# A change to a kernel

A Trainium2 kernel in Tile. Each change is traced through the code before it is run; then its result is given, and at the end why.

## The inputs

From the reference program:

~~~python
D_MODEL = 1024
BATCH = 1
SEQ = 256
DEPTH = 1
D_MIX = D_MODEL
D_LRU = D_MIX // 2
D_ATTN = D_MIX - D_LRU
N_LRU_BLOCKS = 8
LRU_BLOCK = D_LRU // N_LRU_BLOCKS
CONV_WIDTH = 4
LRU_C = 8.0
N_HEADS = 8
HEAD_DIM = D_ATTN // N_HEADS
MOBA_BLOCK = 256
MOBA_TOPK = 3
Q_CHUNK = 32
REL_BUCKETS = 32
REL_MAX_DIST = 128
N_GROUPS = 4
EXPERTS_PER_GROUP = 8
N_EXPERTS = N_GROUPS * EXPERTS_PER_GROUP
EXPERT_TOPK = 2
D_EXPERT = 256
MOE_ROWS = 128
LN_EPS = 1e-5
DEEPNORM_ALPHA = (2.0 * DEPTH) ** 0.25
DEEPNORM_BETA = (8.0 * DEPTH) ** -0.25
N_MOD = 6
D_IN_PROJ = 2 * D_LRU + 3 * D_ATTN
kernel_name = 'hymba_rglru_moba_hmoe_deepnorm_layer'
~~~

The reference program's inputs, by name, type and shape:

~~~text
x: float32 [1, 256, 1024]
c: float32 [1, 1024]
w_ada: float32 [1, 1024, 6144]
b_ada: float32 [1, 6144]
w_in: float32 [1, 1024, 2560]
conv_w: float32 [1, 4, 512]
conv_b: float32 [1, 512]
w_gate_a: float32 [1, 8, 64, 64]
b_gate_a: float32 [1, 8, 64]
w_gate_x: float32 [1, 8, 64, 64]
b_gate_x: float32 [1, 8, 64]
lru_lambda: float32 [1, 512]
rel_bias: float32 [32, 8]
norm_lru_g: float32 [1, 512]
norm_attn_g: float32 [1, 512]
w_out: float32 [1, 1024, 1024]
ln1_g: float32 [1, 1024]
ln1_b: float32 [1, 1024]
w_router_group: float32 [1, 1024, 4]
b_router_group: float32 [1, 4]
w_router_expert: float32 [1, 1024, 32]
b_router_expert: float32 [1, 32]
w1: float32 [1, 32, 1024, 256]
w3: float32 [1, 32, 1024, 256]
w2: float32 [1, 32, 256, 1024]
ln2_g: float32 [1, 1024]
ln2_b: float32 [1, 1024]
~~~

## The kernel

This version passes the check below. Parts that the changes do not touch are left out, as marked.

~~~python
import math
from contextlib import ExitStack
import numpy as np
import concourse.bass as bass
import concourse.tile as tile
from concourse import mybir
from concourse._compat import with_exitstack
F32 = mybir.dt.float32
F32R = mybir.dt.float32r
BF = mybir.dt.bfloat16
I32 = mybir.dt.int32
U32 = mybir.dt.uint32
AF = mybir.ActivationFunctionType
OP = mybir.AluOpType
AX = mybir.AxisListType
PSUM = bass.MemoryType.PSUM
DRAM = bass.MemoryType.DRAM
S, D = 256, 1024
H, DH = 8, 64
NE, DE = 32, 256
KD = D // 128
# ... lines 22 to 30 left out
NU = 1 + U128 + U64 + U32N
class Pack:
    def __init__(self):
        self.cols, self.at, self.n = [], {}, 0
    def put(self, name, a):
        a = np.asarray(a)
        b = np.zeros((128, a.shape[1]), np.float32)
        b[:a.shape[0]] = a
        self.at[name] = (self.n, a.shape[1])
        self.n += a.shape[1]
        self.cols.append(b)
# ... lines 42 to 48 stand in the diff
    bucket = np.where(n < half, n, np.minimum(big, NB - 1))
    oh = np.zeros((NB + 1, 384))
    oh[bucket, np.arange(384)] = rel >= 0
    oh[NB] = rel < 0
    return oh
# ... lines 54 to 60 stand in the diff
    k.put("seg", np.tile(np.concatenate([(e > 0)] * 3), (128, 1)))
    k.put("p", p[:, None])
def pack_inputs(i):
    a = Pack()
    a.put("c", i["c"].reshape(128, KD))
    a.put("ident", np.eye(128))
    a.put("bcol", i["b_ada"].reshape(48, 128).T)
    p = np.arange(128)
    a.put("iota", np.tile(p, (128, 1)))
    a.put("slot", p[:, None] + 128 * np.arange(NU)[None, :])
    a.put("ubase", np.tile(128 * np.arange(NU), (128, 1)))
# ... lines 72 to 77 stand in the diff
    a.put("par", np.concatenate(par, 0).T)
    b = Pack()
    shape_constants(b)
    wr = np.concatenate([i["w_router_expert"][0], i["w_router_group"][0]], 1)
    b.put("wr", wr.reshape(128, -1))
    b.put("br", np.concatenate([i["b_router_expert"], i["b_router_group"]], 1))
    wg = np.zeros((128, 4, 2, 128), np.float32)
    for g, name in ((0, "w_gate_a"), (1, "w_gate_x")):
        w = i[name][0].reshape(4, 2, 64, 64)
        for s in range(2):
            wg[s * 64:(s + 1) * 64, :, g, s * 64:(s + 1) * 64] = w[:, s].transpose(1, 0, 2)
    wg = np.ascontiguousarray(wg.reshape(128, -1))
    ln = np.concatenate([i["ln1_g"], i["ln1_b"], i["ln2_g"], i["ln2_b"]], 0)
    rb = np.concatenate([i["rel_bias"], np.full((1, H), NEG, np.float32)], 0)
    rb = np.ascontiguousarray(np.concatenate([buckets(), rb], 1).astype(np.float32))
    return a, b, wg, rb, np.ascontiguousarray(ln)
PAR = {"cw": 0, "cb": 16, "ba": 20, "bx": 24, "lam": 28, "gl": 32, "ga": 36}
def arrays_of(inputs):
    i = {k: np.asarray(v) for k, v in inputs.items()}
    a, b, wg, rb, ln = pack_inputs(i)
    r = {k: np.ascontiguousarray(i[k]) for k in ("x", "w_ada", "w_in", "w_out", "w1", "w3", "w2")}
    r["b_ada"] = np.ascontiguousarray(i["b_ada"].reshape(12, 512))
    r["pack_a"], r["pack_b"], r["w_gate"], r["rb"], r["ln"] = a.array(), b.array(), wg, rb, ln
    return r, a.at, b.at
@with_exitstack
def layer(ctx: ExitStack, tc: tile.TileContext, at_a, at_b, x, w_ada, b_ada, w_in, w_out, w1, w3, w2,
          pack_a, pack_b, w_gate, rb, ln, out, dbg=None):
    nc = tc.nc
    te, ve, se, ge, sy = nc.tensor, nc.vector, nc.scalar, nc.gpsimd, nc.sync
# ... lines 107 to 110 left out
    cst = ctx.enter_context(tc.tile_pool(name="cst", bufs=1))
# ... lines 112 to 114 left out
    psa = psc.enter_context(tc.tile_pool(name="psa", bufs=1, space=PSUM, reuse_waits="tile"))
    psp = psc.enter_context(tc.tile_pool(name="psp", bufs=3, space=PSUM, reuse_waits="tile"))
    psx_ = ctx.enter_context(ExitStack())
    psx = psx_.enter_context(tc.tile_pool(name="psx", bufs=4, space=PSUM, side="right", reuse_waits="tile"))
    chain = ctx.enter_context(ExitStack())
    tmp = chain.enter_context(tc.tile_pool(name="tmp", bufs=2, side="right", reuse_waits="tile"))
    ch = chain.enter_context(tc.tile_pool(name="ch", bufs=1, side="right", reuse_waits="tile"))
    mox = ctx.enter_context(tc.tile_pool(name="mox", bufs=1))
    front = ctx.enter_context(ExitStack())
    misc = front.enter_context(tc.tile_pool(name="mis", bufs=1, reuse_waits="tile")).tile([128, 4096], F32, name="misc")
    early = ctx.enter_context(ExitStack())
    split_pool = early.enter_context(tc.tile_pool(name="spl", bufs=1, reuse_waits="tile"))
    ul = split_pool.tile([128, 2, KD, 256], F32R, name="ul")
    arena = cst.tile([128, 28672], F32, name="arena")
    X = arena[:, 20480:28672]
    def slot(i):
        return arena[:, i * 4096:(i + 1) * 4096]
    def t4(i):
        return X[:, 4096 + i * 1024:4096 + (i + 1) * 1024].rearrange("p (a b) -> p a b", a=4)
    turn = [0]
    def bank(pool=None):
        turn[0] += 1
        return (pool or (psx, psp)[turn[0] % 2]).tile([128, 512], F32, name="b")
    def abank():
        return psa.tile([128, 512], F32, name="a")
    xt = ch.tile([128, 2, D], F32, name="xt")
# ... lines 141 to 147 stand in the diff
    def K(name, rows=128):
        o, w = at_b[name]
        return pkb[:rows, o:o + w]
    def P(name, m, n=1):
        o = at_a["par"][0] + PAR[name] + m
        return pka[:, o:o + n]
    ada = w_ada[0].rearrange("(p k) n -> p k n", k=KD)
    win = w_in[0].rearrange("(k p) n -> p k n", p=128)
    wov = w_out[0].rearrange("(k p) n -> p k n", p=128)
    def load(s, src):
        n, w = src.shape[1:]
        t = (slot(s) if isinstance(s, int) else s).rearrange("p (k n) -> p k n", k=n)
        for h in range(2):
            q = slice(h * n // 2, (h + 1) * n // 2)
            sy.dma_start(t[:, q], src[:, q])
        return t
    def load_vec(v, q, s):
        return load(s, ada[:, 4 * q:4 * q + 4, v * D:(v + 1) * D])
    def load_ada(g, q, s):
        return load(s, ada[:, 2 * q:2 * q + 2, g * 2048:(g + 1) * 2048])
    def load_win(j, s):
        return load(s, win[:, :, j * 512:(j + 1) * 512])
    def load_wo(j, s):
        return load(s, wov[:, 4 * j:4 * j + 4])
    se.dma_start(pka, pack_a)
    rbt = misc[:NB + 1, 3072:3464]
# ... lines 174 to 176 left out
    AD, W = {}, {}
# ... lines 178 to 183 left out
    ident = A("ident")
    negh = cst.tile([128, 2], F32, name="negh")
    ve.memset(negh, -0.5)
    ones32 = ch.tile([128, 32], F32, name="ones32")
    ve.memset(ones32, 1.0)
# ... lines 189 to 192 left out
    onesf = ch.tile([128, 128], F32, name="onesf")
    ge.memset(onesf, 1.0)
    oneb = ch.tile([128, 128], BF, name="oneb")
    ge.memset(oneb, 1.0)
    def rstd_of(dst, var):
        ve.tensor_scalar(dst, var, EPS, None, op0=OP.add)
        ge.tensor_tensor(dst, dst, negh[:, :dst.shape[1]], op=OP.pow)
    def stats(src):
        st = tmp.tile([128, 2, 6], F32, name="bst")
        mv = tmp.tile([128, 2], F32, name="bmv", bufs=4)
        rs = tmp.tile([128, 1], F32, name="brs", bufs=4)
        for h in range(2):
            ve.bn_stats(st[:, h], src[h] if isinstance(src, (list, tuple)) else src[:, h * 512:(h + 1) * 512])
        ve.bn_aggr(mv, st)
        rstd_of(rs, mv[:, 1:2])
        return mv, rs
    sil = ch.tile([128, KD], F32, name="sil")
    se.activation(sil, A("c"), AF.Tanh, scale=0.5)
    ve.tensor_scalar(sil, sil, 0.5, 0.5, op0=OP.mult, op1=OP.add)
    ve.tensor_mul(sil, sil, A("c"))
# ... lines 213 to 220 stand in the diff
    nx = ch.tile([128, 2, D], F32, name="nx")
    nxT = [bank(psx) for _ in range(4)]
    for i in range(2):
        mv, rs = stats(xt[:, i])
        ve.tensor_scalar(nx[:, i], xt[:, i], mv[:, 0:1], rs, op0=OP.subtract, op1=OP.mult)
        for k in range(KD):
            te.transpose(nxT[k // 2][:, (k % 2) * 256 + i * 128:(k % 2) * 256 + i * 128 + 128],
                         nx[:, i, k * 128:(k + 1) * 128], ident)
    nT = X[:, 6144:8192].rearrange("p (k t) -> p k t", k=KD)
    for b in range(4):
        q = slice(2 * b, 2 * b + 2)
        n = nxT[b].rearrange("p (k t) -> p k t", k=2)
        se.activation(ul[:, 0, q], n, AF.Copy)
        ve.tensor_copy(nT[:, q], n)
        ve.tensor_sub(ul[:, 1, q], n, ul[:, 0, q])
# ... lines 236 to 242 stand in the diff
    lam = P("lam", 0, 4)
    a_, w_, s_, q_, acc_, r_ = [sp[:, i] for i in range(6)]
    ve.tensor_scalar(a_, lam, -1.0, None, op0=OP.mult)
    ve.tensor_tensor(a_, a_, lam, op=OP.max)
    se.activation(w_, a_, AF.Exp, scale=-1.0)
    ge.tensor_scalar(s_, w_, 2.0, None, op0=OP.add)
    ve.reciprocal(s_, s_)
    ge.tensor_mul(s_, s_, w_)
    ge.tensor_mul(q_, s_, s_)
    ge.memset(acc_, 1.0 / 19)
    for n in range(8, -1, -1):
        ge.tensor_mul(acc_, acc_, q_)
        ge.tensor_scalar(acc_, acc_, 1.0 / (2 * n + 1), None, op0=OP.add)
    ge.tensor_mul(acc_, acc_, s_)
    ve.tensor_scalar(r_, lam, -1.0, 0.0, op0=OP.mult, op1=OP.max)
    ge.tensor_scalar(acc_, acc_, 2.0, None, op0=OP.mult)
    ge.tensor_add(r_, r_, acc_)
    cs = ch.tile([128, 2, 4], F32, name="cs")
    ge.tensor_scalar(cs[:, 0], r_, -0.5 * LRU_C, None, op0=OP.mult)
    ge.tensor_scalar(cs[:, 1], r_, 0.5 * LRU_C, None, op0=OP.mult)
    def vec_cols(v):
        pa = abank()
        for k in range(KD):
            for j in range(4):
                te.matmul(pa[32 * j:32 * j + 32, 0:256], cd[:, k], V1[v, k // 4][:, k % 4, j * 256:(j + 1) * 256],
                          start=(k == 0), stop=(k == KD - 1), skip_group_check=True, tile_position=(0, 32 * j))
        r = tmp.tile([128, 256], F32, name="row", bufs=1)
# ... lines 270 to 278 left out
    def rows_of(w, scale=None):
        units.extend((w, k, scale) for k in range(KD))
    def ahead(n):
        while len(split) < min(n, len(units)):
            w, k, scale = units[len(split)]
# ... lines 284 to 287 left out
            else:
                se.activation(t[:, 0], w[:, k], AF.Copy, scale=scale[:, k:k + 1])
                ve.scalar_tensor_tensor(t[:, 1], w[:, k], scale[:, k:k + 1], t[:, 0], op0=OP.mult, op1=OP.subtract)
            split.append(t)
    def half(bs, m):
        return bs[m // 2][:, (m % 2) * 256:(m % 2) * 256 + 256]
    parts3 = ((0, 0), (0, 1), (1, 0))
    def proj_T(u, pool, after=None):
        bs = [bank(pool) for _ in range(2)]
        for k in range(KD):
            ahead(u + k + 4)
            t = split[u + k]
            for m in range(4):
                for a, b in parts3:
                    te.matmul(half(bs, m), t[:, a, m * 128:(m + 1) * 128], ul[:, b, k], start=(k + m % 2 + a + b == 0),
                              stop=(k == KD - 1 and a == 1), skip_group_check=True)
            if after:
                after(k)
        return bs
    rows_of(W["x"], mod1[:, 1])
    px = proj_T(0, psp)
    W["y"] = load_win(1, 0)
    sy.dma_start(pkb, pack_b)
    rows_of(W["y"])
    p = vec_cols(0)
# ... lines 313 to 319 stand in the diff
    ve.tensor_copy(shd, mod1[:, 0, :, None].to_broadcast([128, KD, 32]))
    def u_part(k):
        se.activation(ul[:, 0, k], nT[:, k], AF.Identity, scale=mod1[:, 1, k:k + 1], bias=mod1[:, 0, k:k + 1])
        (ge if k % 2 else ve).tensor_scalar(nT[:, k], nT[:, k], mod1[:, 1, k:k + 1], mod1[:, 0, k:k + 1], op0=OP.mult,
                                            op1=OP.add)
        ve.tensor_sub(ul[:, 1, k], nT[:, k], ul[:, 0, k])
    u_part(0)
    u_part(1)
    pb = bank(psx)
    for k in range(KD):
        j = k % 4
# ... lines 331 to 340 stand in the diff
        se.activation(xl[:, m], half(px, m), AF.Identity, bias=xb[:, m:m + 1])
    def conv(m):
        se.activation(xc[:, m], xl[:, m], AF.Identity, scale=P("cw", 12 + m), bias=P("cb", m))
        for j in range(1, 4):
            ve.scalar_tensor_tensor(xc[:, m, j:], xl[:, m, :S - j], P("cw", (3 - j) * 4 + m), xc[:, m, j:],
                                    op0=OP.mult, op1=OP.add)
    def after_y(k):
        if k < 6:
            u_part(k + 2)
        if k == 0:
            se.activation(rowx, pb, AF.Copy)
        elif k == 2:
            pb2 = bank(psp)
            for j in range(4):
                te.matmul(pb2[:, j:j + 1], rowx[:, j * 128:(j + 1) * 128], inv32, start=True, stop=True)
            ve.tensor_copy(xb, pb2[:, 0:4])
        elif k < 7 and k > 2:
            shift(k - 3)
        if k > 4:
            conv(k - 5)
    rows_of(W["q"])
    py = proj_T(8, psx, after_y)
    W["v"] = load_win(4, 0)
    gy = nx[:, 1].rearrange("p (m t) -> p m t", m=4)
    for b in range(2):
# ... lines 366 to 384 stand in the diff
        eid = ch.tile([128, NS], F32, name="eid")
        for j in range(NS):
            ve.scalar_tensor_tensor(row, rank, float(RS + j), K("e"), op0=OP.is_equal, op1=OP.mult, accum_out=eid[:, j:j + 1])
        ve.tensor_scalar(eos, eid, 128.0, None, op0=OP.mult)
    stat = ch.tile([128, NE], F32, name="stat")
# ... lines 390 to 408 stand in the diff
    av, tv = t4(0), tha
    a2 = t4(1)
    hs = t4(1)
# ... lines 412 to 417 stand in the diff
                for g in range(2):
                    if m % 2 == 0:
                        pg[g].append(bank(psx))
                    te.matmul(half(pg[g], m), wg[:, m, g], xc[:, m], start=True, stop=True)
            for m in range(4):
                se.activation(tha[:, m], half(pg[0], m), AF.Tanh, scale=0.5, bias=hb[:, m:m + 1])
                se.activation(thx[:, m], half(pg[1], m), AF.Tanh, scale=0.5, bias=hb[:, 4 + m:5 + m])
        elif k == 5:
            for m in range(4):
                se.activation(av[:, m], tha[:, m], AF.Exp, scale=cs[:, 0, m:m + 1], bias=cs[:, 0, m:m + 1])
        elif k == 6:
            for m in range(4):
                se.activation(tv[:, m], tha[:, m], AF.Tanh, scale=cs[:, 1, m:m + 1], bias=cs[:, 1, m:m + 1])
# ... lines 431 to 436 stand in the diff
        elif k == 1:
# ... lines 438 to 443 stand in the diff
        elif k == 6:
            ve.tensor_mul(hs, hs, gy)
    qT = nx[:, 0].rearrange("p (m t) -> p m t", m=4)
    kT = nx[:, 1].rearrange("p (m t) -> p m t", m=4)
    pa1 = abank()
    ada_mm(1, 0, pa1)
    AD[1, 2] = load_ada(1, 2, 1)
    rows_of(W["k"])
    pq = proj_T(16, psp, after_q)
# ... lines 453 to 506 stand in the diff
    def v_part(k):
        ahead(32 + k + 4)
        t = split[32 + k]
        for i in range(2):
            for wa, ua in parts3:
# ... lines 512 to 543 stand in the diff
            k = 4 * part + m
            te.matmul(p, mT[:, k, i * 128:(i + 1) * 128], wo[k // 4][:, k % 4, h * 512:(h + 1) * 512],
                      start=(m == 0), stop=(m == 3))
        return p
    def base(i, h):
        p = wo_mm(i, h, 0)
        sl = slice(h * 512, (h + 1) * 512)
        ve.scalar_tensor_tensor(xt[:, i, sl], p, rl[:, i:i + 1], xt[:, i, sl], op0=OP.mult, op1=OP.add)
    mod2p = mox.tile([128, 2, 8], F32, name="mod2p")
    def mod2_cols(o, rows, lo):
        p = bank(psp)
        for h in range(2):
            for k in range(KD):
                te.matmul(p[64 * h:64 * h + 64, k:k + 1], rows[:, k::KD], sel4[:, lo + h:lo + h + 1],
                          start=True, stop=True, skip_group_check=True, tile_position=(0, 64 * h))
        se.activation(mod2p[:, o], p[:, 0:8], AF.Copy, bias=float(o))
    g1b = X[:, 3072:4096]
    for h in range(2):
# ... lines 562 to 584 stand in the diff
    AD[2, 3] = load_ada(2, 3, last)
    merge = ctx.enter_context(ExitStack())
    merge_pool = merge.enter_context(tc.tile_pool(name="mrg", bufs=1, reuse_waits="tile"))
    mT = merge_pool.tile([128, 8, 256], F32, name="mT")
    lnb = merge_pool.tile([128, 2, D], F32, name="lnb")
    for k in range(4):
        ge.tensor_mul(wo[1][:, k], wo[1][:, k], g1b)
    for i in range(2):
        se.activation(xt[:, i], xt[:, i], AF.Copy, scale=ALPHA)
    for m in range(4):
        ve.tensor_scalar(mT[:, m], hs[:, m], P("gl", m), None, op0=OP.mult)
    lnr = t4(2).rearrange("p a b -> p (a b)")
    sy.dma_start(lnr[0:33:32], ln[0:2])
    pa2 = abank()
    ex = {"w1": w1[0].rearrange("e (p k) f -> (e p) (k f)", k=KD), "w3": w3[0].rearrange("e (p k) f -> (e p) (k f)", k=KD),
          "w2": w2[0].rearrange("e (p k) f -> (e p) (k f)", k=2)}
    srows = []
    def load_static(e, part):
        if not srows:
            srows.extend(nc.values_load(eos[0:1, j:j + 1], engines=[mybir.EngineType.SP], min_val=0, max_val=(NE - 1) * 128)
# ... lines 605 to 676 stand in the diff
        for h in range(2):
            ve.bn_stats(st[:, h], src[:, h * 512:(h + 1) * 512])
        return st, mv
    def bn_end(st, mv):
        rs = tmp.tile([128, 1], F32, name="brs", bufs=4)
# ... lines 682 to 693 stand in the diff
        for h in range(2):
            sl = slice(h * 512, (h + 1) * 512)
            ve.scalar_tensor_tensor(xt[:, i, sl], xt[:, i, sl], mv[:, 0:1], lnb[:, 0, sl], op0=OP.subtract, op1=OP.mult)
# ... lines 697 to 722 stand in the diff
        ge.tensor_scalar(nmr[:, i:i + 1], mv[:, 0:1], rs, -1.0, op0=OP.mult, op1=OP.mult)
        se.activation(n2[:, i], x2[:, i], AF.Identity, scale=rs, bias=nmr[:, i:i + 1])
# ... lines 725 to 758 stand in the diff
    ei = ch.tile([128, 2, 8], U32, name="ei")
    mk = ch.tile([128, 2, NE], F32, name="mk")
    om = ch.tile([128, 2, 2, NE], F32, name="om")
    mb = ch.tile([128, 2, NE], BF, name="mb")
    def top(i):
        ve.max(sm[:, i], lg[:, i, NE:40])
        ve.max_index(gi[:, i], sm[:, i], lg[:, i, NE:40])
        ve.tensor_scalar(mk[:, i], K("grp"), gi[:, i, 0:1], NEG, op0=OP.not_equal, op1=OP.mult)
        ve.tensor_add(mk[:, i], mk[:, i], lg[:, i, :NE])
        ve.max(em[:, i], mk[:, i])
        ve.max_index(ei[:, i], em[:, i], mk[:, i])
        for k in range(2):
# ... lines 771 to 777 stand in the diff
    dump("lg", lg)
    p = bank(psp)
    te.matmul(p[:, 64:96], oneb, mb[:, 0], start=True, stop=False)
    te.matmul(p[:, 64:96], oneb, mb[:, 1], start=False, stop=True)
    te.matmul(p[:, 0:32], trib, mb[:, 0], start=True, stop=True)
    te.matmul(p[:, 32:64], oneb, mb[:, 0], start=True, stop=False)
    te.matmul(p[:, 32:64], trib, mb[:, 1], start=False, stop=True)
    ns = ch.tile([128, NE], F32, name="ns")
    r = ch.tile([128, NE], F32, name="r")
    blk = ch.tile([128, 3, NE], F32, name="blk")
    inc = ch.tile([128, 3, NE], F32, name="inc")
    ve.tensor_sub(ns, p[:, 64:96], stat)
    ve.tensor_scalar(r, ns, 192.0, None, op0=OP.is_gt)
    ve.scalar_tensor_tensor(blk[:, 0], ns, 64.0, r, op0=OP.is_gt, op1=OP.add)
    ve.scalar_tensor_tensor(r, blk[:, 0], -128.0, ns, op0=OP.mult, op1=OP.add)
    ve.tensor_scalar(blk[:, 1], r, 32.0, None, op0=OP.is_gt)
    ve.scalar_tensor_tensor(blk[:, 2], r, 0.0, blk[:, 1], op0=OP.is_gt, op1=OP.subtract)
    ve.tensor_tensor_scan(inc.rearrange("p a e -> p (a e)"), K("seg"), blk.rearrange("p a e -> p (a e)"), 0.0,
                          op0=OP.mult, op1=OP.add)
    eidc = ch.tile([128, 4], F32, name="eidc")
    jnk = ch.tile([128, NE], F32, name="jnk")
    for a in range(3):
        ve.scalar_tensor_tensor(jnk, inc[:, a], K("p"), onesf[:, :NE], op0=OP.is_le, op1=OP.mult,
                                accum_out=eidc[:, a:a + 1])
# ... lines 802 to 813 left out
    p2 = bank(psp)
# ... lines 815 to 819 left out
    pl = ch.tile([128, 6, NE], F32, name="pl")
# ... lines 821 to 830 left out
    def fetch(a, ks, at, what="132", sync=False):
        for part, name, lo in (("13", "w1", 0), ("13", "w3", 2048), ("2", "w2", 0)):
            if part in what:
                for k, i in zip(ks, at):
                    to = place[i][part == "2"][:, lo:lo + 2048]
                    with tc.If((sync_n if sync else pool_n)[a] > k):
                        if sync:
                            row = nc.values_load(eoi[0:1, a, k:k + 1], engines=[mybir.EngineType.SP], min_val=0,
# ... lines 839 to 881 left out
    ve.tensor_reduce(sl4, om, axis=AX.X, op=OP.add)
# ... lines 883 to 919 left out
    mo = ctx.enter_context(tc.tile_pool(name="mo", bufs=1, side="right", reuse_waits="tile"))
# ... lines 921 to 926 left out
    lnr = mo.tile([128, 512], F32, name="lnr")
    for i in range(2):
        sy.dma_start(lnr[64 * i:64 * i + 33:32], ln[2 + i:3 + i].rearrange("a (h n) -> (a h) n", h=2))
    pm = ctx.enter_context(tc.tile_pool(name="pm", bufs=4, space=PSUM, reuse_waits="tile"))
    xg.append(mo.tile([128, KD, 256], F32, name="xg1"))
# ... lines 932 to 936 left out
    hh = mo.tile([128, 256], F32, name="hh")
    hT = mo.tile([128, 2, 128], F32, name="hT")
    def combine(h):
        sl = slice(h * 512, (h + 1) * 512)
# ... lines 941 to 943 left out
    def unit(u, ng, at, x, c, then=None, before=True):
# ... lines 945 to 949 left out
        ve.scalar_tensor_tensor(junk, srow, col, wrow, op0=OP.is_equal, op1=OP.mult, accum_out=ws)
# ... lines 951 to 972 left out
        for h in range(2):
            p = mbank()
            sl = slice(h * 512, (h + 1) * 512)
            for j in range(2):
                for g in range(ng):
                    te.matmul(p[g * w:(g + 1) * w], hT[:, j, g * w:(g + 1) * w],
                              place[at[g]][1][:, j * 1024 + h * 512:j * 1024 + (h + 1) * 512], start=(j == 0), stop=(j == 1),
                              skip_group_check=True, tile_position=(0, g * w))
            ys = mo.tile([128, 512], F32, name="ys", bufs=2)
            q = 512 >> h
            for o in range(0, 512, q):
                sl = slice(h * 512 + o, h * 512 + o + q)
                ve.scalar_tensor_tensor(ys[:, o:o + q], p[:, o:o + q], ws, g2b[:, sl], op0=OP.mult, op1=OP.mult)
                se.activation(yh[:, sl], ys[:, o:o + q], AF.Copy)
            for o in range(0, 512, q):
                sl = slice(h * 512 + o, h * 512 + o + q)
# ... lines 989 to 1001 left out
    def first_of_c(at, what="132", sync=True):
# ... lines 1003 to 1055 left out
    tmp = mo
# ... lines 1057 to 1059 left out
    for i, h in ((1, 1), (0, 0), (0, 1), (1, 0)):
        sl = slice(h * 512, (h + 1) * 512)
        mv, rs = ms[i]
# ... lines 1063 to 1084 left out
~~~

## The check

Each version is built for the chip and then run in the instruction-level simulator with its race detector on. The run must end, and the outputs must be finite and agree with the reference within bounds. A version can fail by a data race, a semaphore race, a deadlock, NaN or inf, wrong values, a read of memory that it has not written, or a refusal by the build. The simulator fills memory that was never written with NaN and refuses most reads of bytes that still belong to an earlier tile. Tile gives a tile its slot at its first write; tiles of one tag take their slots in the order in which the code first writes them, while other ready work may be reordered; a deadlock over slots is found when the kernel is built. The race detector takes semaphore waits and drains, with what follows from them, as order. Queue order serves between TensorE's matmuls and transposes, except in the row-tile case below; on another engine it does not order a compute instruction's write after an earlier compute instruction's read, whatever the distance. It also counts as data races, when nothing orders them, two engines on one PSUM bank and 32-partition quadrant, reads included; two matmuls from different row tiles of one tiling mode into one bank and quadrant; and two Pool instructions in which different Q7 cores both read or both write the same 16 partitions, the cores being counted from each operand's start partition. A wait on an engine's compute instruction covers its earlier compute instructions. Most reads of SBUF or PSUM bytes last written under another tensor's name are refused, padding included.

## Change 1, to the kernel above

~~~diff
--- before.py
+++ after.py
@@ -42,7 +42,7 @@
     def array(self):
         return np.ascontiguousarray(np.concatenate(self.cols, 1))
 def buckets():
-    rel = 255 - np.arange(384)
+    rel = np.arange(384) - 127
     n = np.maximum(rel, 0)
     half = NB // 2
     big = half + np.floor(np.log(np.maximum(n, 1) / half) / math.log(MAXD / half) * half + 1e-9).astype(int)
@@ -54,7 +54,6 @@
 def shape_constants(k):
     p = np.arange(128)
     e = np.arange(NE)
-    k.put("flip", np.eye(128)[::-1])
     k.put("before", (p[:, None] < p[None, :]).astype(np.float32))
     k.put("e", np.tile(e, (128, 1)))
     k.put("grp", np.tile(e // 8, (128, 1)))
@@ -72,6 +71,7 @@
     prior = np.stack([i["b_router_expert"][0], np.repeat(i["b_router_group"][0], NE // 4)])
     a.put("prow", np.tile(prior.reshape(1, -1), (128, 1)))
     a.put("pcol", prior.T)
+    a.put("lcol", np.concatenate([i["ln1_g"].reshape(128, KD), i["ln1_b"].reshape(128, KD)], 1))
     par = [i["conv_w"][0].reshape(16, 128), i["conv_b"].reshape(4, 128), i["b_gate_a"].reshape(4, 128),
            i["b_gate_x"].reshape(4, 128), i["lru_lambda"].reshape(4, 128), i["norm_lru_g"].reshape(4, 128),
            i["norm_attn_g"].reshape(4, 128)]
@@ -141,7 +141,7 @@
     pka = cst.tile([128, pack_a.shape[1]], F32, name="pka")
     pkb = ch.tile([128, pack_b.shape[1]], F32, name="pkb")
     wgt = misc[:, 0:1024]
-    b12 = misc[:12, 2560:3072]
+    brows = misc[:, 2048:3072].rearrange("p (g n) -> p g n", g=2)
     def A(name):
         o, w = at_a[name]
         return pka[:, o:o + w]
@@ -213,8 +213,6 @@
     cd = ch.tile([128, KD, 32], F32, name="cd")
     ve.tensor_copy(cd, sil[:, :, None].to_broadcast([128, KD, 32]))
     sel4 = ident[:, 0:128:32]
-    selb = ch.tile([12, 12, 32], F32, name="selb")
-    ve.tensor_copy(selb, ident[:12, :12, None].to_broadcast([12, 12, 32]))
     pv = bank(psp)
     te.matmul(pv[:H, :384], rbt[:, 384:392], rbt[:, 0:384], start=True, stop=True)
     vr = misc[:H, 2048:2432]
@@ -236,7 +234,7 @@
     ve.tensor_copy(vr, pv[:H, :384])
     vrd = drm.tile([H, 384], F32, name="vrd")
     se.dma_start(vrd, vr)
-    Tr = X[:, 2048:4096]
+    T = X[:, 0:2048].rearrange("p (h j) -> p h j", h=H)
     hb = ch.tile([128, 8], F32, name="hb")
     ge.tensor_scalar(hb, P("ba", 0, 8), 0.5, None, op0=OP.mult)
     sp = ch.tile([128, 6, 4], F32, name="sp")
@@ -313,7 +311,8 @@
     ahead(9)
     W["q"] = load_win(2, 3)
     sy.dma_start(wgt, w_gate)
-    sy.dma_start(b12, b_ada)
+    ge.memset(brows[:, 0], 0.0)
+    sy.dma_start(brows[0:128:32, 0], b_ada[4:8])
     AD[1, 0] = load_ada(1, 0, 1)
     ve.tensor_add(mod1[:, 0], p, A("bcol")[:, 0:8])
     shd = misc[:, 3072:3328].rearrange("p (k n) -> p k n", k=KD)
@@ -331,10 +330,9 @@
         te.matmul(pb[32 * j:32 * j + 32], shd[:, k], W["x"][:, k], start=(k < 4), stop=(k >= 4), skip_group_check=True,
                   tile_position=(0, 32 * j))
     W["k"] = load_win(3, 2)
-    sy.dma_start(Tr.rearrange("p (h j) -> p h j", h=H),
-                 bass.AP(tensor=vrd.tensor, offset=vrd.offset, ap=[[1, 128], [384, H], [1, 256]]))
+    sy.dma_start(T, bass.AP(tensor=vrd.tensor, offset=vrd.offset, ap=[[1, 128], [384, H], [1, 256]]))
     AD[1, 1] = load_ada(1, 1, 4)
-    rowx = misc[:, 2048:2560]
+    rowx = brows[:, 1]
     xb = ch.tile([128, 4], F32, name="xb")
     xl, xc = t4(0), t4(1)
     def shift(m):
@@ -366,19 +364,21 @@
         se.activation(gy[:, 2 * b:2 * b + 2].rearrange("p a b -> p (a b)"), py[b], AF.Gelu_apprx_tanh)
     trib = ch.tile([128, 128], BF, name="trib")
     ge.tensor_copy(trib, K("before"))
-    def early_experts():
-        prior = misc[:, 3328:3393]
-        over = misc[:NE, 3456:3520].rearrange("p (a b) -> p a b", a=2)
+    prior = misc[:, 3328:3393]
+    over = misc[:NE, 3456:3520].rearrange("p (a b) -> p a b", a=2)
+    def compare_priors():
         row, col = prior[:, :NE], prior[:NE, 2 * NE:]
         ve.tensor_add(row, A("prow")[:, :NE], A("prow")[:, NE:])
         ve.tensor_add(col, A("pcol")[:NE, 0:1], A("pcol")[:NE, 1:2])
         ve.tensor_scalar(over[:, 0], row[:NE], col, None, op0=OP.is_lt)
         ve.scalar_tensor_tensor(over[:, 1], row[:NE], col, K("before")[:NE, :NE], op0=OP.is_equal, op1=OP.mult)
         ve.tensor_add(over[:, 0], over[:, 0], over[:, 1])
+    def rank_priors():
         p = bank(psx)
         te.matmul(p[:, :NE], onesf[:NE], over[:, 0], start=True, stop=True)
-        rank = prior[:, NE:2 * NE]
-        ve.tensor_copy(rank, p[:, :NE])
+        ve.tensor_copy(prior[:, NE:2 * NE], p[:, :NE])
+    def early_experts():
+        row, rank = prior[:, :NE], prior[:, NE:2 * NE]
         ve.tensor_scalar(stat, rank, RS - 0.5, 32.0, op0=OP.is_gt, op1=OP.mult)
         ve.scalar_tensor_tensor(stat, rank, RS + NS - 0.5, stat, op0=OP.is_lt, op1=OP.mult)
         ve.tensor_scalar(e32, rank, 32.0, -32.0 * RS, op0=OP.mult, op1=OP.add)
@@ -390,19 +390,13 @@
     e32 = ch.tile([128, NE], F32, name="e32")
     eos = ch.tile([128, NS], I32, name="eos")
     def ada_mm(g, q, pt):
-        if q == 0:
-            for j in range(4):
-                te.matmul(pt[32 * j:32 * j + 32], selb[:, 4 * g + j], b12, start=True, stop=False,
-                          skip_group_check=True, tile_position=(0, 32 * j))
         for k in range(2):
             for j in range(4):
                 te.matmul(pt[32 * j:32 * j + 32], cd[:, 2 * q + k], AD[g, q][:, k, j * 512:(j + 1) * 512],
-                          start=False, stop=(q == 3 and k == 1), skip_group_check=True, tile_position=(0, 32 * j))
-    nrow = [0]
-    def ada_rows(pt):
-        r = misc[:, 1024 + 512 * nrow[0]:1536 + 512 * nrow[0]]
-        nrow[0] += 1
-        se.activation(r, pt, AF.Copy)
+                          start=(q == 0 and k == 0), stop=(q == 3 and k == 1), skip_group_check=True, tile_position=(0, 32 * j))
+    def ada_rows(g, pt):
+        r = misc[:, 512 + 512 * g:1024 + 512 * g]
+        ve.tensor_add(r, pt, brows[:, g - 1])
         return r
     wg = wgt.rearrange("p (m g j) -> p m g j", m=4, g=2)
     tha, thx = t4(2), t4(3)
@@ -412,6 +406,8 @@
     def after_q(k):
         if k == 0:
             conv(3)
+        elif k == 1:
+            compare_priors()
         elif k == 3:
             pg = [[], []]
             for m in range(4):
@@ -431,6 +427,7 @@
             ve.scalar_tensor_tensor(thx, thx, 1.0, xc, op0=OP.add, op1=OP.mult)
         elif k == 7:
             ve.tensor_mul(a2, av, av)
+            rank_priors()
     def after_k(k):
         if k == 0:
             ve.scalar_tensor_tensor(a2, a2, 1.0, tv, op0=OP.add, op1=OP.mult)
@@ -438,6 +435,8 @@
             se.activation(a2, a2, AF.Sqrt, scale=0.25)
         elif k == 2:
             ve.tensor_mul(thx, thx, a2)
+        elif k == 3:
+            early_experts()
         elif k == 4:
             for m in range(4):
                 ve.tensor_tensor_scan(hs[:, m], av[:, m], thx[:, m], 0.0, op0=OP.mult, op1=OP.add)
@@ -453,54 +452,76 @@
     AD[1, 3] = load_ada(1, 3, 3)
     for b in range(2):
         se.activation(qT[:, 2 * b:2 * b + 2].rearrange("p a b -> p (a b)"), pq[b], AF.Copy, scale=DH ** -0.5)
-    T = X[:, 0:2048].rearrange("p (h t) -> p h t", h=H)
-    for h in range(4):
-        p = bank(psx)
-        te.matmul(p, K("flip"), Tr[:, h * 512:(h + 1) * 512], start=True, stop=True)
-        se.activation(T[:, 2 * h:2 * h + 2].rearrange("p a b -> p (a b)"), p, AF.Copy)
-    early_experts()
     ada_mm(1, 1, pa1)
     AD[2, 0] = load_ada(2, 0, 4)
     rows_of(W["v"])
+    ge.memset(brows[:, 1], 0.0)
+    sy.dma_start(brows[0:128:32, 1], b_ada[8:12])
     pk = proj_T(24, psp, after_k)
-    wo = [load_wo(0, 2), None]
+    wo = [load_wo(0, 2)]
     ada_mm(1, 2, pa1)
     ada_mm(1, 3, pa1)
-    AD[2, 1] = load_ada(2, 1, 1)
-    AD[2, 2] = load_ada(2, 2, 3)
+    wo.append(load_wo(1, 1))
+    AD[2, 1] = load_ada(2, 1, 3)
     for b in range(2):
-        se.activation(kT[:, 2 * b:2 * b + 2].rearrange("p a b -> p (a b)"), pk[b], AF.Copy)
-    rows1 = ada_rows(pa1)
+        se.activation(kT[:, 2 * b:2 * b + 2], pk[b].rearrange("p (a b) -> p a b", a=2)[:, :, ::-1], AF.Copy)
+    rows1 = ada_rows(1, pa1)
     sqt = t4(0)
     AT = {}
-    def scores(h, pool=None):
-        m, r = h // 2, (h % 2) * 64
+    def heads(i, b):
+        return [4 * (b // 2) + b % 2 + 2 * c for c in range(2)] if i else [b + 2 * c for c in range(4)]
+    def scores(i, b, pool=None):
+        n, w = (2, 256) if i else (4, 128)
         p = bank(pool)
-        te.matmul(p[:, 0:256], qT[r:r + 64, m, 128:256], kT[r:r + 64, m], start=True, stop=True)
-        te.matmul(p[:, 256:384], qT[r:r + 64, m, 0:128], kT[r:r + 64, m, 0:128], start=True, stop=True)
-        s = tmp.tile([128, 384], F32, name="s", bufs=3)
-        z = tmp.tile([128, 6], F32, name="z", bufs=4)
-        AT[h] = s, z
-        ve.tensor_tensor(s[:, 0:256], p[:, 0:256], T[:, h], op=OP.add)
-        ve.tensor_tensor(s[:, 256:384], p[:, 256:384], T[:, h, 128:256], op=OP.add)
-        ve.tensor_reduce(z[:, 0:1], s[:, 0:256], axis=AX.X, op=OP.max, negate=True)
-        ve.tensor_reduce(z[:, 1:2], s[:, 256:384], axis=AX.X, op=OP.max, negate=True)
-        se.activation(s[:, 0:256], s[:, 0:256], AF.Exp, bias=z[:, 0:1], accum_out=z[:, 2:3])
-        se.activation(s[:, 256:384], s[:, 256:384], AF.Exp, bias=z[:, 1:2], accum_out=z[:, 3:4])
-    def norm(h):
-        s, z = AT[h]
-        ve.reciprocal(z[:, 4:6], z[:, 2:4])
-        ve.tensor_scalar(s[:, 0:256], s[:, 0:256], z[:, 4:5], None, op0=OP.mult)
-        ve.tensor_scalar(s[:, 256:384], s[:, 256:384], z[:, 5:6], None, op0=OP.mult)
-    def pt(h):
-        s, _ = AT[h]
+        q3 = p.rearrange("p (a b) -> p a b", a=n)
+        hh = heads(i, b)
+        for c, h in enumerate(hh):
+            m, r = h // 2, (h % 2) * 64
+            te.matmul(q3[:, c], qT[r:r + 64, m, i * 128:(i + 1) * 128], kT[r:r + 64, m, 256 - w:256], start=True, stop=True)
+        s = tmp.tile([128, 512], F32, name="s")
+        z = tmp.tile([128, 12], F32, name="z")
+        s3 = s.rearrange("p (a b) -> p a b", a=n)
+        AT[i, b] = s3, z
+        ve.tensor_tensor(s3, q3, T[:, hh[0]:hh[-1] + 1:2, 0:w], op=OP.add)
+        ve.tensor_reduce(z[:, 0:n], s3, axis=AX.X, op=OP.max, negate=True)
+        for c in range(n):
+            se.activation(s3[:, c], s3[:, c], AF.Exp, bias=z[:, c:c + 1], accum_out=z[:, 4 + c:5 + c])
+    turns = [0]
+    def norm(i, b):
+        s3, z = AT[i, b]
+        n, w = s3.shape[1:]
+        ve.reciprocal(z[:, 8:8 + n], z[:, 4:4 + n])
+        at = turns[0] % 2 * 512
+        turns[0] += 1
+        sn = misc[:, at:at + 512].rearrange("p (a b) -> p a b", a=n)
+        ve.tensor_tensor(sn, s3[:, :, ::-1], z[:, 8:8 + n, None].to_broadcast([128, n, w]), op=OP.mult)
+        AT[i, b] = sn, at
+    def pt(i, b):
+        sn, at = AT[i, b]
+        n, w = sn.shape[1:]
         p = bank()
-        te.transpose(p[:, 0:128], s[:, 256:384], ident)
-        te.transpose(p[:, 128:256], s[:, 0:128], ident)
-        te.transpose(p[:, 256:384], s[:, 128:256], ident)
-        t = tmp.tile([128, 384], F32, name="pT", bufs=2)
-        se.activation(t, p[:, :384], AF.Copy)
-        AT[h] = t
+        for c in range(n):
+            for j in range(w // 128):
+                o = (j * n + c) * 128
+                te.transpose(p[:, o:o + 128], sn[:, c, j * 128:(j + 1) * 128], ident)
+        t = misc[:, 3072 + at:3584 + at]
+        se.activation(t, p, AF.Copy)
+        AT[i, b] = t
+    def pv_mm(i, g):
+        n = 2 if i else 4
+        p = bank()
+        for c in range(n):
+            for j in range(4 // n):
+                for s in range(2):
+                    h = heads(i, 2 * g + s)[c]
+                    te.matmul(p[s * 64:s * 64 + 64, c * 128:c * 128 + 128], V[:, j, h * 64:(h + 1) * 64],
+                              AT[i, 2 * g + s][:, (j * n + c) * 128:(j * n + c) * 128 + 128], start=(j == 0),
+                              stop=(j == 4 // n - 1), skip_group_check=True, tile_position=(0, 64 * s))
+        m0, o = 2 * g, i * 128
+        q = p[:, 0:n * 128].rearrange("p (m t) -> p m t", m=n)
+        se.activation(sqa[:, m0:m0 + n, o:o + 128], q, AF.Square)
+        for m in range(n):
+            ve.tensor_scalar(mT[:, 4 + m0 + m, o:o + 128], q[:, m], P("ga", m0 + m), None, op0=OP.mult)
     V = X[:, 2048:3072].rearrange("p (i d) -> p i d", i=2)
     sqa = t4(3)
     pvv = [bank(psp) for _ in range(2)]
@@ -512,32 +533,20 @@
                 te.matmul(pvv[i], ul[:, ua, k, i * 128:(i + 1) * 128], t[:, wa], start=(k + wa + ua == 0),
                           stop=(k == KD - 1 and wa == 1))
     def rms_rows(sq, pool=None):
+        w = sq.shape[2]
         p = bank(pool)
         for m in range(4):
-            te.matmul(p[32 * m:32 * m + 32, :S], ones32, sq[:, m], start=True, stop=True, skip_group_check=True,
+            te.matmul(p[32 * m:32 * m + 32, :w], ones32, sq[:, m], start=True, stop=True, skip_group_check=True,
                       tile_position=(0, 32 * m))
-        row = tmp.tile([128, S], F32, name="row", bufs=1)
-        se.activation(row, p[:, :S], AF.Copy)
+        row = tmp.tile([128, 256], F32, name="row", bufs=1)[:, :w]
+        se.activation(row, p[:, :w], AF.Copy)
         return row
-    def rms_cols(row, name, pool=None):
+    def rms_cols(row, r, pool=None):
+        n = r.shape[1]
         p2 = bank(pool)
-        for i in range(2):
+        for i in range(n):
             te.matmul(p2[:, i:i + 1], row[:, i * 128:(i + 1) * 128], avg, start=True, stop=True)
-        r = ch.tile([128, 2], F32, name=name)
-        rstd_of(r, p2[:, :2])
-        return r
-    def pv_mm(m):
-        p = bank()
-        for s in range(2):
-            h = 2 * m + s
-            te.matmul(p[s * 64:(s + 1) * 64, 0:256], V[:, 0, h * 64:(h + 1) * 64], AT[h][:, 0:256], start=True,
-                      stop=False, skip_group_check=True, tile_position=(0, 64 * s))
-        for s in range(2):
-            h = 2 * m + s
-            te.matmul(p[s * 64:(s + 1) * 64, 128:256], V[:, 1, h * 64:(h + 1) * 64], AT[h][:, 256:384], start=False,
-                      stop=True, skip_group_check=True, tile_position=(0, 64 * s))
-        se.activation(sqa[:, m], p[:, :S], AF.Square)
-        ve.tensor_scalar(mT[:, 4 + m], p[:, :S], P("ga", m), None, op0=OP.mult)
+        rstd_of(r, p2[:, :n])
     def wo_mm(i, h, part, pool=None):
         p = bank(pool)
         for m in range(4):
@@ -562,23 +571,25 @@
         ge.partition_broadcast(g1b[:, h * 512:(h + 1) * 512], rows1[32 * h:32 * h + 1])
     for k in range(4):
         ge.tensor_mul(wo[0][:, k], wo[0][:, k], g1b)
+    rl = ch.tile([128, 2], F32, name="rl")
+    ra = ch.tile([128, 2], F32, name="ra")
     v_part(0)
     mod2_cols(0, rows1, 2)
     se.activation(sqt, hs, AF.Square)
     v_part(1)
-    scores(0, psx)
+    scores(0, 0, psx)
     v_part(2)
     v_part(3)
     row = rms_rows(sqt, psx)
-    scores(1, psx)
-    norm(0)
+    scores(0, 1, psx)
+    norm(0, 0)
     v_part(4)
-    rl = rms_cols(row, "rl", psx)
+    AD[2, 2] = load_ada(2, 2, 0)
+    rms_cols(row, rl, psx)
     for k in range(5, KD):
         v_part(k)
     for i in range(2):
         se.activation(V[:, i], pvv[i], AF.Copy)
-    wo[1] = load_wo(1, 0)
     early.close()
     late = ctx.enter_context(tc.tile_pool(name="lat", bufs=1, reuse_waits="tile"))
     last = late.tile([128, 4096], F32, name="last")
@@ -605,72 +616,19 @@
                          for j in range(NS))
         src = ex[("w1", "w3", "w2")[part]][bass.ds(srows[e], 128)]
         sy.dma_start(place[e][1] if part == 2 else place[e][0][:, part * 2048:(part + 1) * 2048], src)
-    w2_at = [arena[:, o:o + 2048] for o in (8192, 10240, 0, 2048, 24576, 26624)]
-    place = [(slot(4), w2_at[0]), (slot(1), w2_at[1]), (slot(3), w2_at[2]), (last, w2_at[3])]
+    w2_at = [arena[:, o:o + 2048] for o in (8192, 10240, 4096, 6144, 24576, 26624)]
+    place = [(slot(4), w2_at[0]), (slot(3), w2_at[1]), (slot(0), w2_at[2]), (last, w2_at[3])]
     def statics(*parts):
         for e, part in parts:
             load_static(e, part)
-    scores(2)
-    norm(1)
-    ada_mm(2, 0, pa2)
-    statics((0, 0), (0, 1))
-    pt(0)
-    scores(3)
-    norm(2)
-    ada_mm(2, 1, pa2)
-    statics((1, 0), (1, 1))
-    pt(1)
-    scores(4)
-    norm(3)
-    pv_mm(0)
-    ada_mm(2, 2, pa2)
-    statics((2, 0), (2, 1))
-    pt(2)
-    scores(5)
-    norm(4)
-    base(0, 0)
-    pt(3)
-    scores(6)
-    norm(5)
-    pv_mm(1)
-    base(0, 1)
-    pt(4)
-    scores(7)
-    norm(6)
-    base(1, 0)
-    pt(5)
-    norm(7)
-    pv_mm(2)
-    base(1, 1)
-    statics((0, 2), (1, 2))
-    pt(6)
-    ada_mm(2, 3, pa2)
-    statics((3, 0), (3, 1))
-    rows2 = ada_rows(pa2)
-    for i in range(2):
-        ge.partition_broadcast(lnb[:, i], lnr[32 * i:32 * i + 1])
-    g2b = mox.tile([128, D], F32, name="g2b")
-    for h in range(2):
-        ge.partition_broadcast(g2b[:, h * 512:(h + 1) * 512], rows2[64 + 32 * h:65 + 32 * h])
-    pt(7)
-    pv_mm(3)
     wr = K("wr").rearrange("p (k e) -> p k e", k=KD)
     wsh = t4(1).rearrange("p a b -> p (a b)")[:, 0:KD * 72].rearrange("p (k e) -> p k e", k=KD)
     x2, n2 = xt, nx
     lg = ch.tile([128, 2, 40], F32, name="lg")
     ve.memset(lg, NEG)
-    crow = ch.tile([128, 72], F32, name="crow")
+    crow = ch.tile([128, 144], F32, name="crow")
     aid = ch.tile([128, 128], F32, name="aid")
     ve.tensor_scalar(aid, ident, ALPHA, None, op0=OP.mult)
-    bss = [[wo_mm(0, 0, 1, psx)], []]
-    row = rms_rows(sqa, psp)
-    mod2_cols(1, rows2, 0)
-    ra = rms_cols(row, "ra", psp)
-    bss[0].append(wo_mm(0, 1, 1, psx))
-    bss[1].append(wo_mm(1, 0, 1, psx))
-    bss[1].append(wo_mm(1, 1, 1, psx))
-    load_static(2, 2)
-    load_static(3, 2)
     def bn(i, src):
         st = tmp.tile([128, 2, 6], F32, name="bst")
         mv = tmp.tile([128, 2], F32, name="bmv", bufs=4)
@@ -682,12 +640,12 @@
         ve.bn_aggr(mv, st)
         rstd_of(rs, mv[:, 1:2])
         return mv, rs
-    def z_of(i):
+    def z_of(i, bs):
         st = tmp.tile([128, 2, 6], F32, name="bst")
         mv = tmp.tile([128, 2], F32, name="bmv", bufs=4)
         for h in range(2):
             sl = slice(h * 512, (h + 1) * 512)
-            ve.scalar_tensor_tensor(xt[:, i, sl], bss[i][h], ra[:, i:i + 1], xt[:, i, sl], op0=OP.mult, op1=OP.add)
+            ve.scalar_tensor_tensor(xt[:, i, sl], bs[h], ra[:, i:i + 1], xt[:, i, sl], op0=OP.mult, op1=OP.add)
             ve.bn_stats(st[:, h], xt[:, i, sl])
         return bn_end(st, mv)
     def x2_of(i, mv, rs):
@@ -697,26 +655,98 @@
         for h in range(2):
             sl = slice(h * 512, (h + 1) * 512)
             ve.scalar_tensor_tensor(xt[:, i, sl], xt[:, i, sl], rs, lnb[:, 1, sl], op0=OP.mult, op1=OP.add)
-    def x2_T(i, fill=None):
-        x2T = t4(3 * i).rearrange("p a b -> p (a b)").rearrange("p (k t) -> p k t", k=KD)
+    def raw_T(i):
+        zT = t4(3 * i).rearrange("p a b -> p (a b)").rearrange("p (k t) -> p k t", k=KD)
         for b in range(2):
             p = bank(psp)
             for k in range(4):
-                te.transpose(p[:, k * 128:(k + 1) * 128], x2[:, i, 4 * b + k::KD], ident)
-            se.activation(x2T[:, 4 * b:4 * b + 4], p.rearrange("p (a t) -> p a t", a=4), AF.Copy)
-        if fill:
-            fill()
+                te.transpose(p[:, k * 128:(k + 1) * 128], xt[:, i, 4 * b + k::KD], ident)
+            se.activation(zT[:, 4 * b:4 * b + 4], p.rearrange("p (a t) -> p a t", a=4), AF.Copy)
+        return zT
+    def raw_mm(i, zT):
         p = bank(psp)
         for k in range(KD):
-            te.matmul(p[:, 0:36], x2T[:, k], wsh[:, k, 0:36], start=(k == 0), stop=(k == KD - 1))
+            te.matmul(p[:, 0:36], zT[:, k], wsh[:, k, 0:36], start=(k == 0), stop=(k == KD - 1))
         return p
-    def logits(i, pl, st):
+    def raw_end(i, p, st):
         mv, rs = st
-        t = tmp.tile([128, 36], F32, name="lgt")
-        ve.scalar_tensor_tensor(t, crow[:, 0:36], mv[:, 0:1], pl[:, :36], op0=OP.mult, op1=OP.add)
-        ve.scalar_tensor_tensor(lg[:, i, 0:36], t, rs, crow[:, 36:72], op0=OP.mult, op1=OP.add)
-    merge.close()
-    nhl = ctx.enter_context(tc.tile_pool(name="nhp", bufs=1, reuse_waits="tile")).tile([128, 2, 2, D], F32R, name="nhl")
+        t = tmp.tile([128, 36], F32, name="lgr")
+        ve.scalar_tensor_tensor(t, crow[:, 0:36], mv[:, 0:1], p[:, :36], op0=OP.mult, op1=OP.add)
+        ve.scalar_tensor_tensor(t, t, rs, crow[:, 72:108], op0=OP.mult, op1=OP.add)
+        return t
+    def logits(i, t, st):
+        mv, rs = st
+        ve.scalar_tensor_tensor(t, crow[:, 36:72], mv[:, 0:1], t, op0=OP.mult, op1=OP.add)
+        ve.scalar_tensor_tensor(lg[:, i, 0:36], t, rs, crow[:, 108:144], op0=OP.mult, op1=OP.add)
+    def constants():
+        ve.tensor_tensor(wsh[:, :, 36:72], wr, mod2p[:, 1, :, None].to_broadcast([128, KD, 36]), op=OP.mult)
+        ve.tensor_tensor(wsh[:, :, 0:36], wsh[:, :, 36:72], A("lcol")[:, 0:8, None].to_broadcast([128, KD, 36]), op=OP.mult)
+        p = abank()
+        for k in range(KD):
+            te.matmul(p[:, 0:72], onesf, wsh[:, k], start=(k == 0), stop=(k == KD - 1), skip_group_check=True)
+        for k in range(KD):
+            te.matmul(p[:, 72:108], A("lcol")[:, 8 + k:9 + k].to_broadcast([128, 128]), wsh[:, k, 36:72],
+                      start=False, stop=False, skip_group_check=True)
+            te.matmul(p[:, 108:144], mod2p[:, 0, k:k + 1].to_broadcast([128, 128]), wr[:, k],
+                      start=False, stop=False, skip_group_check=True)
+        te.matmul(p[:, 108:144], onesf[0:1], K("br", 1), start=False, stop=True, skip_group_check=True)
+        se.activation(crow[:, 0:72], p[:, 0:72], AF.Copy, scale=-1.0)
+        se.activation(crow[:, 72:144], p[:, 72:144], AF.Copy)
+    norm(0, 1)
+    pt(0, 0)
+    ada_mm(2, 0, pa2)
+    statics((0, 0), (0, 1))
+    pt(0, 1)
+    scores(1, 0)
+    ada_mm(2, 1, pa2)
+    statics((1, 0), (1, 1))
+    pv_mm(0, 0)
+    norm(1, 0)
+    scores(1, 1)
+    row = rms_rows(sqa[:, :, 0:128])
+    base(0, 0)
+    rms_cols(row, ra[:, 0:1])
+    pt(1, 0)
+    norm(1, 1)
+    base(0, 1)
+    pt(1, 1)
+    bs = [wo_mm(0, h, 1, psx) for h in range(2)]
+    scores(1, 2, psp)
+    pv_mm(1, 0)
+    lnst = [z_of(0, bs)]
+    norm(1, 2)
+    ada_mm(2, 2, pa2)
+    statics((2, 0), (2, 1))
+    zT0 = raw_T(0)
+    for i in range(2):
+        ge.partition_broadcast(lnb[:, i], lnr[32 * i:32 * i + 1])
+    scores(1, 3)
+    ada_mm(2, 3, pa2)
+    statics((3, 0), (3, 1))
+    rows2 = ada_rows(2, pa2)
+    g2b = mox.tile([128, D], F32, name="g2b")
+    for h in range(2):
+        ge.partition_broadcast(g2b[:, h * 512:(h + 1) * 512], rows2[64 + 32 * h:65 + 32 * h])
+    pt(1, 2)
+    norm(1, 3)
+    base(1, 0)
+    pt(1, 3)
+    x2_of(0, *lnst[0])
+    mod2_cols(1, rows2, 0)
+    base(1, 1)
+    statics((0, 2), (1, 2))
+    pv_mm(1, 1)
+    constants()
+    st0 = bn_end(*bn(0, x2[:, 0]))
+    bs = [wo_mm(1, 0, 1, psx)]
+    row = rms_rows(sqa[:, :, 128:256], psp)
+    pl0 = raw_mm(0, zT0)
+    rms_cols(row, ra[:, 1:2], psp)
+    bs.append(wo_mm(1, 1, 1, psx))
+    statics((2, 2), (3, 2))
+    t0 = raw_end(0, pl0, lnst[0])
+    logits(0, t0, st0)
+    lnst.append(z_of(1, bs))
     place += [(misc, w2_at[4]), (X[:, 0:4096], w2_at[5])]
     nmr = ch.tile([128, 2], F32, name="nmr")
     def parts(i, mv, rs):
@@ -725,34 +755,23 @@
         se.activation(nhl[:, 0, i], n2[:, i], AF.Copy)
     def low_part(i):
         ge.tensor_sub(nhl[:, 1, i], n2[:, i], nhl[:, 0, i])
-    x2_of(0, *z_of(0))
-    for o in (1, 0):
-        ve.tensor_tensor(wsh[:, :, 36 * (1 - o):36 * (1 - o) + 36], wr, mod2p[:, o, :, None].to_broadcast([128, KD, 36]),
-                         op=OP.mult)
-    st0 = bn_end(*bn(0, x2[:, 0]))
-    lnst = z_of(1)
     psx_.close()
     accp = ctx.enter_context(tc.tile_pool(name="accp", bufs=1, space=PSUM, side="right", reuse_waits="tile"))
     acc = [[accp.tile([128, 512], F32, name=f"acc{i}{h}") for h in range(2)] for i in range(2)]
     def acc_init(i):
         for h in range(2):
             te.matmul(acc[i][h], aid, x2[:, i, h * 512:(h + 1) * 512], start=True, stop=False, skip_group_check=True)
-    def constants():
-        p = abank()
-        for k in range(KD):
-            te.matmul(p[:, 0:72], onesf, wsh[:, k], start=(k == 0), stop=False, skip_group_check=True)
-        te.matmul(p[:, 36:72], onesf[0:1], K("br", 1), start=False, stop=True, skip_group_check=True)
-        se.activation(crow[:, 0:36], p[:, 0:36], AF.Copy, scale=-1.0)
-        se.activation(crow[:, 36:72], p[:, 36:72], AF.Copy)
-        acc_init(0)
-    pl0 = x2_T(0, constants)
+    zT1 = raw_T(1)
+    pl1 = raw_mm(1, zT1)
+    acc_init(0)
+    x2_of(1, *lnst[1])
+    st1 = bn(1, x2[:, 1])
+    t1 = raw_end(1, pl1, lnst[1])
+    merge.close()
+    nhl = ctx.enter_context(tc.tile_pool(name="nhp", bufs=1, reuse_waits="tile")).tile([128, 2, 2, D], F32R, name="nhl")
     parts(0, *st0)
     low_part(0)
-    x2_of(1, *lnst)
-    st1 = bn(1, x2[:, 1])
-    pl1 = x2_T(1)
     st1 = bn_end(*st1)
-    logits(0, pl0, st0)
     sm = ch.tile([128, 2, 8], F32, name="sm")
     em = ch.tile([128, 2, 8], F32, name="em")
     gi = ch.tile([128, 2, 8], U32, name="gi")
@@ -771,7 +790,7 @@
             ve.tensor_scalar(om[:, k, i], K("e"), ei[:, i, k:k + 1], None, op0=OP.is_equal)
         ve.tensor_add(mb[:, i], om[:, 0, i], om[:, 1, i])
     top(0)
-    logits(1, pl1, st1)
+    logits(1, t1, st1)
     top(1)
     parts(1, *st1)
     low_part(1)
~~~

### Trace

1. Hunks in order.
- `buckets`: `rel = c - 127`; `flip` is removed; `lcol` ([128,16], ln1 gain and bias) is added.
- `brows = misc[:, 2048:3072]` replaces `b12` and `selb`; `rowx` moves to 2560:3072.
- `T = X[:, 0:2048]` is filled directly by the DMA.
- `early_experts` is split over `after_q` (k=1, k=7) and `after_k` (k=3).
- `ada_mm` starts at q=0, k=0; `ada_rows` adds the bias on VectorE.
- Slots: `wo[1]` to 1, `AD[2,1]` to 3, `AD[2,2]` to 0; `place` and `w2_at` are changed.
- `kT` is reversed; attention is batched by bank; tags `s` and `z` get 2 buffers; `sn` and `pT` live in `misc`.
- `rms_rows` and `rms_cols` work per token half.
- Logits come from raw `z`; `crow` is 144 wide; `merge.close()` moves later.

2. Does the bias match the reversed keys? `T[p,h,j] = vrd[h, p+j]`, so rel = p+j-127. The largest column is 127+255 = 382, inside 384. For i=1 the query is 128+p and column j is key 255-j, so rel = p+j-127. For i=0, `kT[..., 128:256]` column j is key 127-j, so rel = p-127+j, read from `T[..., 0:128]`. Both agree. `s3[:, :, ::-1]` restores ascending keys for `V`.

3. Does the earlier write of `X[:, 0:2048]` destroy live data? These bytes are the lower half of `slot(5)`. No printed load names slot 5. The printed readers `vec_cols(0)` and the `W["x"]` matmuls precede the DMA. The lines that place the first loads are left out.

4. Bias rows. `brows[0:128:32, 0]` takes `b_ada[4:8]`, so row 4g+j lands on partition 32j, matching columns `j*512` of group g. The other partitions hold the memset's 0.0, so `rows1` and `rows2` are finite everywhere. Their readers select partitions 0, 32, 64, 96: `sel4`, `rows1[32*h]`, `rows2[64+32*h]`. The first memset follows `se.dma_start(vrd, vr)`, and the second follows the last `rowx` matmul in `after_y`. Both are overlaps inside one tile, which Tile turns into waits. `r` sits at 1024:1536 and 1536:2048, clear of `sn` at 0:1024.

5. `ada_mm` flags. Each j is its own quadrant. `start` at q=0, k=0 opens each quadrant, and seven accumulating matmuls follow. `psa` has one buffer: `pa1` is released by `ada_rows(1)`, `pa2` by `ada_rows(2)`, and `constants()` comes after the latter.

6. Row tiles in `scores`. `heads(0,0)` = 0,2,4,6 and `heads(0,1)` = 1,3,5,7. `heads(1,b)` = (0,2), (1,3), (4,6), (5,7). Each list has one parity, so one `r` and one row tile writes each bank. The Trainium skill, "PSUM — Partial Sum Buffer", forbids concurrent writes to a bank only across row tiles. The stride-2 slice of `T` picks the same heads. In `z`, columns 0:n, 4:4+n and 8:8+n are each written before they are read.

7. Two-deep rotation. The `at` values run 0, 512, 0, 512, 0, 512.
- `sn` at 0: `norm(0,0)`, `pt(0,0)`, `norm(1,0)`, `pt(1,0)`, `norm(1,2)`, `pt(1,2)`.
- `sn` at 512: the same alternation for b odd.
- `t` at 3072 and 3584: `pv_mm(0,0)` precedes `pt(1,0)`, and `pv_mm(1,0)` precedes `pt(1,2)`.
- `wgt` (0:1024) is last read at `after_q` k=3, and `prior` (3328:3393) at `after_k` k=3. Both come before these writes.
- At most two `s` tiles are live, since each `norm` precedes the `scores` two places later.

8. `pv_mm`. For i=0, h = s+2c and block c. For i=1, h = 4g+s+2c, m = 2g+c, and block j*2+c, matching `o` in `pt`. Trip c=0 starts at j=0 in each half and accumulates at j=1. The start of c=1 clears bits only after c=0 is finished, and the data stays. `pt` writes all four 128-column blocks before the 512-wide copy.

9. Arena slots, last reader and then new load.
- Slot 1: `ada_mm(1,2)`, then `wo[1]`; later `wo_mm(1,1,1)`, then `statics((2,2),(3,2))` at 4096 and 6144.
- Slot 3: `ada_mm(1,3)`, `AD[2,1]`, `ada_mm(2,1)`, expert 1.
- Slot 0: `v_part(4)` calls `ahead(40)`, which splits units up to 39, all of `W["v"]`. `AD[2,2]`, `ada_mm(2,2)` and expert 2 follow.
- Slot 4: `ada_mm(2,0)`, then expert 0.
- Slot 2: `base(1,1)` is the last reader of `wo[0]`, then 8192 and 10240 are loaded.
- `last`: `ada_mm(2,3)`, then expert 3.
Every load follows its reader.

10. Logit algebra. x2 = (z-mv)·g·rs + b, W' = `wsh[36:72]`, W'' = W'·g. Then x2·W' = rs·(z·W'' - mv·ΣW'') + b·W', which is `raw_end` with `crow[0:36]` and `crow[72:108]`. `logits` adds mv2·(-ΣW'), scales by rs2, and adds shift·wr + br from 108:144. `lcol`, `wr` and `xt[:, i, 4*b+k::KD]` all index d = 8p+k.

11. Written-bits in `constants`. The k=0 start clears the whole bank on four quadrants. The first matmuls into 72:108 and 108:144 find clear bits and overwrite, and later ones add. This is the first-matmul-only idiom with disjoint columns that the same PSUM page gives.

12. New operands. The two broadcast `lhsT` operands keep the partition in dim 0 and have column step 0, in fp32. The Trainium skill, "TensorE: Matmul & The Clock Gate", gives a column-step range that includes 0, but only for the non-fp32 fast load. For fp32, and for a step of -1 on a ScalarE PSUM read, the Trainium skill does not say; these two points stay open. `ve.tensor_add(r, pt, brows)` has one PSUM input, and the Pool memsets touch SBUF only.

13. Order of the tail. `raw_T(0)` lies between `z_of(0)` and `x2_of(0)`, and `raw_T(1)` between `z_of(1)` and `x2_of(1)`. `lnb` is broadcast before `x2_of(0)`. `ra[:, 0:1]` and `ra[:, 1:2]` are written before their `z_of`. `zT1` overwrites `sqa` after the last `rms_rows`, and `wsh` overwrites `hs` after the `mT` scaling. The tail makes four tiles each of `bmv` and `brs`, and each tag has four buffers. `merge.close()` now follows the last `lnb` read.

14. Slots and space. `psx` (4) holds two `bs` banks plus at most one more. `psp` (3) holds `pl0` with the short-lived `rms` banks. In `tmp`, `s` and `pT` fall from 4608+3072 to 4096 bytes, so no sum is needed.

15. Weighing. No traced step reaches a fault. The riskiest new access is `load_ada(2, 2, 0)` over `W["v"]` in mid-projection, closed by `ahead(32 + k + 4)` at k=4. The residual risk is a build refusal of the step-0 or reversed operands of step 12. The version is expected to pass.

Verdict before the run: it passes the check (chance of passing: 76 in 100).

### Result

The version passed the check.

## Why change 1 passed

A near version failed with a data race:

~~~text
PsumBankConflict: PSUM bank conflict (core 0): PE WRITE(b_1033) and the earlier PE WRITE(b_1033) both use PSUM bank 7, partitions 0-31, and nothing orders them: the earlier instruction is PE instruction #551 and engine PE is only synchronized with PE instructions through #522. PSUM collision: two Tensor Engine matmuls from different row tiles (stationary operands at SBUF partitions 0 and 64, tiling mode 64x128) write the same PSUM bank quadrant (partitions 0-127 and 0-127) without ordering. The PE array runs different row tiles of one tiling mode concurrently; on trn2 this is NRT error 1004 (PSUM_COLLISION) at 4 or more fp32 columns per matmul and silently wrong sums at 1-2 columns.
[cut]
~~~

From that version to this one (the hunks that bear on the fault; 3 others are left out):

~~~diff
--- before.py
+++ after.py
@@ -469,10 +469,12 @@
     sqt = t4(0)
     AT = {}
+    def heads(i, b):
+        return [4 * (b // 2) + b % 2 + 2 * c for c in range(2)] if i else [b + 2 * c for c in range(4)]
     def scores(i, b, pool=None):
         n, w = (2, 256) if i else (4, 128)
         p = bank(pool)
         q3 = p.rearrange("p (a b) -> p a b", a=n)
-        for c in range(n):
-            h = n * b + c
+        hh = heads(i, b)
+        for c, h in enumerate(hh):
             m, r = h // 2, (h % 2) * 64
             te.matmul(q3[:, c], qT[r:r + 64, m, i * 128:(i + 1) * 128], kT[r:r + 64, m, 256 - w:256], start=True, stop=True)
@@ -481,5 +483,5 @@
         s3 = s.rearrange("p (a b) -> p a b", a=n)
         AT[i, b] = s3, z
-        ve.tensor_tensor(s3, q3, T[:, n * b:n * b + n, 0:w], op=OP.add)
+        ve.tensor_tensor(s3, q3, T[:, hh[0]:hh[-1] + 1:2, 0:w], op=OP.add)
         ve.tensor_reduce(z[:, 0:n], s3, axis=AX.X, op=OP.max, negate=True)
         for c in range(n):
~~~

The deciding rule is stated both in the Trainium skill, "PSUM — Partial Sum Buffer", and in the message, and the two agree. Matmuls from different row tiles of one tiling mode must not write one bank and quadrant unordered, even at disjoint columns.

The change packs 4 or 2 heads into one bank in `scores`. The row tile comes from `r = (h % 2) * 64`, the start partition of `qT[r:r + 64, ...]`. Before the change each head had its own `bank(pool)`, so only one `r` wrote a bank.

`heads(i, b)` keeps that property by stepping heads by 2: (0,2,4,6), (1,3,5,7), (0,2), (1,3), (4,6), (5,7). Each bank sees one `r`, and queue order then serves. The slice `T[:, hh[0]:hh[-1] + 1:2, 0:w]` takes the bias of the same heads.

The near version used `h = n * b + c`, so `r` alternated 0, 64 into blocks `q3[:, c]` of one bank. This matches the message: "stationary operands at SBUF partitions 0 and 64, tiling mode 64x128", outputs on partitions 0-127. The pair is likely c=0 and c=1 of `scores(0, 0, psx)`; the message does not name the call. These matmuls write 128 or 256 columns, above the 4 at which the page reports error 1004. A chip run of either version: not run.

The trace in hindsight. The forecast was right. Step 6 decided it by listing the heads of each bank, although step 15 ranked `load_ada(2, 2, 0)` as the riskiest access instead.

Step 6 is false in "forbids concurrent writes to a bank only across row tiles": that holds between two TensorE writes, but the page also forbids any two different engines on one bank and quadrant.

Step 3 rested on the left-out lines that place the first loads. The result settles the doubts of step 12 for the build and the simulator: the step-0 fp32 `lhsT` operands and the `::-1` PSUM read were accepted and gave values within bounds. On the chip they are not run.

To carry over. When a change packs several matmuls with 64-partition operands into one PSUM bank, list the operand start partition of every matmul per bank and quadrant and confirm that each bank and quadrant gets a single row tile, or that a wait or an explicit drain orders the matmuls from different row tiles; disjoint output columns do not separate them.
